# A change to a kernel

A Trainium2 kernel in raw Bass. Each change is traced through the code before it is run; then its result is given, and at the end why.

## The inputs

From the reference program:

~~~python
D_MODEL = 1024
BATCH = 1
SEQ = 1024
DEPTH = 1
DEC_BATCH = 8
DEC_SEQ = 8
PAST_LEN = 1024
PAGE_SIZE = 128
N_HEADS = 16
HEAD_DIM = 64
N_KV_HEADS = 4
GQA_GROUP = N_HEADS // N_KV_HEADS
WINDOW = 128
ATTN_BLOCK = WINDOW
Q_DIM = N_HEADS * HEAD_DIM
KV_DIM = N_KV_HEADS * HEAD_DIM
N_BUCKETS = 32
MAX_EXACT = N_BUCKETS // 2
MAX_DISTANCE = 128
D_CONV = D_MODEL
CONV_WIDTH = 31
N_GROUPS = 4
EXPERTS_PER_GROUP = 8
N_EXPERTS = N_GROUPS * EXPERTS_PER_GROUP
TOP_K = 2
D_EXPERT = 256
MOE_BLOCK = 128
EPS = 1e-6
IN_DIM = 2 * D_CONV + Q_DIM + 2 * KV_DIM + 2 * D_MODEL
SPLITS = [D_CONV, 2 * D_CONV, 2 * D_CONV + Q_DIM, 2 * D_CONV + Q_DIM + KV_DIM,
          2 * D_CONV + Q_DIM + 2 * KV_DIM, 2 * D_CONV + Q_DIM + 2 * KV_DIM + D_MODEL]
kernel_name = "hybrid_conformer_swa_hmoe_step"
_drawn_inputs = setup_inputs
def setup_inputs(seed: int = 0) -> dict:
    key = jax.random.key(seed)
    ks = jax.random.split(key, 28)
    def nrm(k, shape, scale):
        return jax.random.normal(k, shape, jnp.float32) * scale
    return {
        "x_prompt": nrm(ks[0], (BATCH, SEQ, D_MODEL), 1.0),
        "x_sample": nrm(ks[1], (DEC_BATCH, DEC_SEQ, D_MODEL), 1.0),
        "state_conv": nrm(ks[2], (DEC_BATCH, CONV_WIDTH - 1, D_CONV), 0.5),
        "cache_k": nrm(ks[3], (DEC_BATCH, WINDOW, N_KV_HEADS, HEAD_DIM), 1.0),
        "cache_v": nrm(ks[4], (DEC_BATCH, WINDOW, N_KV_HEADS, HEAD_DIM), 1.0),
        "norm_attn_g": 1.0 + nrm(ks[5], (D_MODEL,), 0.05),
        "w_in": nrm(ks[6], (D_MODEL, IN_DIM), D_MODEL ** -0.5),
        "q_norm_g": 1.0 + nrm(ks[7], (HEAD_DIM,), 0.05),
        "k_norm_g": 1.0 + nrm(ks[8], (HEAD_DIM,), 0.05),
        "rel_bias": nrm(ks[9], (N_BUCKETS, N_HEADS), 0.5),
        "attn_sinks": nrm(ks[10], (N_HEADS,), 0.5),
        "w_dw": nrm(ks[11], (CONV_WIDTH, D_CONV), CONV_WIDTH ** -0.5),
        "b_dw": nrm(ks[12], (D_CONV,), 0.02),
        "conv_ln_g": 1.0 + nrm(ks[13], (D_CONV,), 0.05),
        "conv_ln_b": nrm(ks[14], (D_CONV,), 0.02),
        "w_conv_out": nrm(ks[15], (D_CONV, D_MODEL), D_CONV ** -0.5),
        "b_conv_out": nrm(ks[16], (D_MODEL,), 0.02),
        "w_attn_out": nrm(ks[17], (Q_DIM, D_MODEL), Q_DIM ** -0.5),
        "w_out": nrm(ks[18], (D_MODEL, D_MODEL), D_MODEL ** -0.5),
        "norm_ffn_g": 1.0 + nrm(ks[19], (D_MODEL,), 0.05),
        "w_grp": nrm(ks[20], (D_MODEL, N_GROUPS), D_MODEL ** -0.5),
        "b_grp": nrm(ks[21], (N_GROUPS,), 0.01),
        "w_router": nrm(ks[22], (D_MODEL, N_EXPERTS), D_MODEL ** -0.5),
        "b_router": nrm(ks[23], (N_EXPERTS,), 0.01),
        "w_gate": nrm(ks[24], (N_EXPERTS, D_MODEL, D_EXPERT), D_MODEL ** -0.5),
        "w_up": nrm(ks[25], (N_EXPERTS, D_MODEL, D_EXPERT), D_MODEL ** -0.5),
        "w_down": nrm(ks[26], (N_EXPERTS, D_EXPERT, D_MODEL), D_EXPERT ** -0.5),
    }
def setup_inputs(seed=0):
    import zlib
    import numpy as np
    out = dict(_drawn_inputs(seed))
    spreads = {}
    factors = {'q_norm_g': 2.931,
     'attn_sinks': 7.774,
     'conv_ln_b': 3.376,
     'b_grp': 23.667,
     'b_router': 2.704}
    for name, (base, spread) in spreads.items():
        noise = np.random.default_rng([zlib.crc32(name.encode()), seed]).standard_normal(out[name].shape)
        drawn = base * np.exp(spread * noise) if base else spread * noise
        out[name] = jnp.asarray(drawn.astype(out[name].dtype))
    for name, factor in factors.items():
        out[name] = (out[name] * factor).astype(out[name].dtype)
    return out
~~~

## The kernel

This version passes the check below. Parts that the changes do not touch are left out, as marked.

~~~python
from contextlib import ExitStack
import numpy as np
import concourse.bass as bass
from concourse import mybir
F32 = mybir.dt.float32
F16 = mybir.dt.float16
I32 = mybir.dt.int32
U32 = mybir.dt.uint32
ALU = mybir.AluOpType
ACT = mybir.ActivationFunctionType
AX = mybir.AxisListType
ds = bass.ds
P = 128
D = 1024
KC = D // P
SEQ = 1024
NSEQ, DSEQ = 8, 8
T = SEQ + NSEQ * DSEQ
NT = SEQ // P
TT = NT + 1
TP = TT * P
THIRD = 364
TM = 3 * THIRD
TS = NSEQ * DSEQ
HS = TS // 2
SU = 8
HD, NH, NKV = 64, 16, 4
GQ = NH // NKV
KVW = NKV * HD
QKVW = D + 2 * KVW
WIN = 128
SW = WIN + HS
NB = 32
RW = 383
COPIES = 32
TAPS = 31
HIST = TAPS - 1
SLEN = HIST + DSEQ
GLU_W = HIST + SEQ + NSEQ * SLEN
COL_A, COL_B, COL_Q, COL_GA, COL_GB = 0, D, 2 * D, 2 * D + QKVW, 3 * D + QKVW
IN_DIM = 4 * D + QKVW
NG, EPG = 4, 8
# ... lines 43 to 48 stand in the diff
RP = 8 + NE
EPS = 1e-6
NEG = -1.0e30
S_X, S_W, S_H = 64.0, 128.0, 32.0
UNSCALE = 1.0 / (S_X * S_W)
class OnChip:
    pass
def mm3(pe, out, stat, mov, start, stop):
    pe.matmul(out, stat[0], mov[0], start=start, stop=False)
    pe.matmul(out, stat[0], mov[1], start=False, stop=False)
    return pe.matmul(out, stat[1], mov[0], start=False, stop=stop)
def rows_on_partitions(ap, count, width):
    return bass.AP(tensor=ap.tensor, offset=ap.offset, ap=[[0, count], [1, width]])
def high_weights(g):
    return g.big[:, 0:KC * QKVW // 2].bitcast(F16).rearrange("p (k n) -> p k n", k=KC)
def attention_phase(nc, sem, g, A):
    with ExitStack() as c:
        def sb(name, shape, dt):
            return c.enter_context(nc.sbuf_tensor(name, shape, dt))
        def ps(name, shape, dt):
            return c.enter_context(nc.psum_tensor(name, shape, dt))
        w_h, w_l = high_weights(g), g.w_qkv_l
        lent_h, lent_l = (buf[:].rearrange("p k n -> p (k n)").bitcast(F32) for buf in (g.oT_h, g.oT_l))
        x_in = lent_h[:, 0:4 * D].rearrange("p (a n) -> p a n", a=4)
        xg = lent_l[:, 0:2 * D].rearrange("p (a n) -> p a n", a=2)
# ... lines 74 to 122 left out
        w_high, w_low, sum_done, mean_done, rstd_done, xg_done, xT_done, x_high, xT_free = (
            sem("n_" + n) for n in ("w_high", "w_low", "sum", "mean", "rstd", "xg", "xT", "high", "xT_free"))
# ... lines 125 to 201 left out
        def _(pool):
# ... lines 203 to 218 left out
            for i0 in range(0, P, COPIES):
                pool.dma_start(bias[i0:i0 + COPIES],
                               bass.AP(tensor=A["dist_dram"].tensor, offset=P - 1 - i0,
# ... lines 222 to 230 left out
            for b4 in range(4):
                for r in range(GQ):
                    row = (b4 * GQ + r) * DSEQ
                    for own, first, count in ((0, 0, WIN), (1, WIN + b4 * DSEQ, DSEQ)):
                        pool.dma_start(g.s_bias[row:row + DSEQ, :, first:first + count],
                                       bass.AP(tensor=A["dist_dram"].tensor, offset=r * RW + P - 1 + own * WIN,
                                               ap=[[NH * RW - 1, DSEQ], [GQ * RW, NKV], [1, count]])).then_inc(sbias_ld, 16)
                    pool.dma_start(g.s_nsink[row:row + DSEQ, :],
                                   bass.AP(tensor=A["attn_sinks"].tensor, offset=r,
                                           ap=[[0, DSEQ], [GQ, NKV]]),
                                   allow_slow_non_contiguous=True).then_inc(ssnk_ld, 16)
            with pool.Fori(2, TT) as t:
# ... lines 243 to 246 left out
        def _(act):
# ... lines 248 to 255 left out
            def x_turned(t):
                act.wait_ge(xT_done, t + 1)
# ... lines 258 to 274 left out
            def split_qkv(t):
# ... lines 276 to 279 left out
                for half in range(2):
                    r = slice(half * HD, (half + 1) * HD)
# ... lines 282 to 352 left out
            with act.Fori(1, NT - 1) as t:
# ... lines 354 to 357 left out
        def _(dve):
# ... lines 359 to 361 left out
            dve.tensor_tensor(by_dist[:], psP[0:NH, 0:RW], mask[:], ALU.add).then_inc(dist_done, 1)
            def x_scale(t):
                dve.wait_ge(sum_done, t + 1)
                dve.tensor_scalar(x_ms[:, t:t + 1], x_ss[:, t:t + 1], 1.0 / D, EPS, ALU.mult, ALU.add).then_inc(mean_done, 1)
                dve.wait_ge(rstd_done, t + 1)
                dve.scalar_tensor_tensor(xg[:, t % 2], x_in[:, t % 4], x_rstd[:, t:t + 1], x_gain,
# ... lines 368 to 376 left out
            def mean_squares(t):
                dve.wait_ge(sq_done, t + 1)
                dve.tensor_reduce(ss[:], sq[:].rearrange("p (h d) -> p h d", d=HD), AX.X, ALU.add).then_inc(ss_done, 1)
                dve.wait_ge(ss_done, t + 1)
                dve.tensor_scalar(ms[:], ss[:], 1.0 / HD, EPS, ALU.mult, ALU.add).then_inc(ms_done, 1)
# ... lines 382 to 399 left out
            def split_qkv(t):
# ... lines 401 to 404 left out
                for half in range(2):
                    r = slice(half * HD, (half + 1) * HD)
# ... lines 407 to 411 left out
            def logits(t, grp, lo):
                n, s = 4 * t + grp, grp % 2
                dve.wait_ge(s_done, n + 1)
                dve.scalar_tensor_tensor(prob[:, s, :, lo:], psS[:, s, :, lo:], 1.0 / (S_X * S_X * 8.0),
                                         bias[:, grp * GQ:(grp + 1) * GQ, lo:], op0=ALU.mult,
                                         op1=ALU.add).then_inc(s_free, 1)
# ... lines 418 to 425 left out
            def denominator(t, grp):
# ... lines 427 to 429 left out
                dve.tensor_tensor(dent[:, s], den[:, s], esk[:, s], ALU.add).then_inc(dent_done, 1)
# ... lines 431 to 474 left out
            dve.memset(g.oT_h[:, :, T:TP], 0.0).then_inc(setup_done, 1)
            dve.memset(g.oT_l[:, :, T:TP], 0.0).then_inc(setup_done, 1)
# ... lines 477 to 507 left out
            with dve.Fori(1, NT) as t:
# ... lines 509 to 514 left out
        def _(pe):
# ... lines 516 to 519 left out
            def x_turn(t):
# ... lines 521 to 523 left out
                for k in range(KC):
                    last = pe.transpose(psT[:, k, :], xg[:, t % 2, k * P:(k + 1) * P], g.ident[:])
                last.then_inc(xT_done, 1)
            def early_pieces(t, pair):
                pe.wait_ge(w_low, 2 * pair + 2)
                for nb in range(3):
                    cols = slice(nb * 512, (nb + 1) * 512)
# ... lines 531 to 535 left out
            def half_piece(t, nb, half):
                if half == 0:
                    pe.wait_ge(proj_free, 3 * t + nb)
                cols = slice(nb * 512, (nb + 1) * 512)
# ... lines 540 to 653 left out
            with pe.Fori(1, NT - 1) as t:
# ... lines 655 to 661 left out
def conv_phase(nc, sem, g, A):
    with ExitStack() as c:
        def sb(name, shape, dt):
            return c.enter_context(nc.sbuf_tensor(name, shape, dt))
# ... lines 666 to 724 left out
        def sample_oT(buf, r):
            rows = slice((r % 2) * HD, (r % 2 + 1) * HD)
            return buf[rows, :, SEQ:SEQ + TS].rearrange("d (a g e) n -> d a g e n", a=2, e=2)[:, :, :, r // 2]
# ... lines 728 to 760 left out
        def _(sp):
# ... lines 762 to 765 left out
            sp.sem_inc(w_ld, 16 * W32)
            with sp.Fori(W32, NP) as n:
# ... lines 768 to 771 left out
        def _(pool):
            pool.wait_ge(setup, 1)
            with pool.Fori(0, KC) as k:
# ... lines 775 to 791 left out
        def _(act):
# ... lines 793 to 803 left out
            def first_taps(k, p):
                act.wait_ge(glu_done, 2 * k + 1)
                act.wait_ge(even_done, k)
                act.sem_inc(taps_go, 1)
# ... lines 808 to 811 left out
                act.sem_inc(taps_go, 1)
                act.activation(y_odd, glu[:, p, 1:1 + SEQ], ACT.Copy,
                               scale=taps[:, ds(k, 1), 1:2].rearrange("p a b -> p (a b)")).then_inc(odd_done, 1)
            def sample_taps(k, p):
                act.wait_ge(glu_done, 2 * k + 2)
                act.sem_inc(taps_go, 1)
# ... lines 818 to 903 left out
            with act.Fori(1, KC // 2) as u:
# ... lines 905 to 944 left out
        def _(dve):
            dve.memset(glu[:, :, 0:HIST], 0.0).then_inc(setup, 1)
            dve.memset(ones[:], 1.0 / D).then_inc(setup, 1)
            dve.sem_inc(w_low, W32 - 1)
            dve.sem_inc(glu_free, 2)
# ... lines 950 to 954 left out
            def gated(i):
                dve.wait_ge(ex_mm, 2 * i + 2)
                dve.wait_ge(gb_out, i + 1)
                dve.scalar_tensor_tensor(thirds(gate_b[:]), thirds(gate_b[:]), 1.0, psa[:, :, 0:THIRD], op0=ALU.add,
                                         op1=ALU.mult).then_inc(v_out, 1)
            def chunk(k, p):
# ... lines 961 to 963 left out
                dve.scalar_tensor_tensor(glu[:, p, HIST:HIST + SEQ], th[:, 0:SEQ], 1.0, a_s[:, 0:SEQ],
                                         op0=ALU.add, op1=ALU.mult).then_inc(glu_done, 1)
                seqs = glu[:, p, HIST + SEQ:].rearrange("p (b n) -> p b n", b=NSEQ)
                dve.scalar_tensor_tensor(seqs[:, :, HIST:], th[:, SEQ:T].rearrange("p (b i) -> p b i", b=NSEQ), 1.0,
                                         a_s[:, SEQ:T].rearrange("p (b i) -> p b i", b=NSEQ),
                                         op0=ALU.add, op1=ALU.mult).then_inc(glu_done, 1)
            def sample_operands():
                for a in range(2):
                    rows = slice(a * HD, (a + 1) * HD)
                    dve.wait_ge(s_q_high, a + 1)
                    dve.scalar_tensor_tensor(s_qT_l[rows], ps_q[:, a], g.gq64[0:HD, 0:1], s_qT_h[rows],
                                             op0=ALU.mult, op1=ALU.subtract).then_inc(s_q_low, 1)
                dve.wait_ge(s_kn_high, 2)
                for a in range(2):
                    rows = slice(a * HD, (a + 1) * HD)
                    dve.scalar_tensor_tensor(s_kn_l[rows], ps_k[:, a], S_X, s_kn_h[rows],
# ... lines 980 to 989 left out
            def sample_softmax():
                for grp in range(NKV):
                    dve.wait_ge(s_mm, grp + 1)
                    dve.scalar_tensor_tensor(s_p[:, 2 * grp:2 * grp + 2], ps_s[:, grp % 2], 1.0 / (S_X * S_X * 8.0),
                                             g.s_bias[:, grp:grp + 1].to_broadcast([P, 2, SW]),
                                             op0=ALU.mult, op1=ALU.add).then_inc(s_logit, 1)
# ... lines 996 to 1006 left out
                dve.memset(y[:, :, T:TM], 0.0).then_inc(setup, 1)
# ... lines 1008 to 1010 left out
                dve.tensor_tensor(s_st[:, 5], s_st[:, 3], s_st[:, 4], ALU.add).then_inc(s_stat, 1)
# ... lines 1012 to 1036 left out
            def conv(k, p, u, first=False):
                seqs = glu[:, p, HIST + SEQ:].rearrange("p (b n) -> p b n", b=NSEQ)
                y_p = row(y, k)[:, 0:SEQ]
                y_s = row(y, k)[:, SEQ:T]
# ... lines 1041 to 1043 left out
                for j in range(2, TAPS):
# ... lines 1045 to 1048 left out
                    dve.scalar_tensor_tensor(y_j, glu[:, p, j:j + SEQ], tap, y_j, op0=ALU.mult,
                                             op1=ALU.add).then_inc(tap_done, 1)
# ... lines 1051 to 1061 left out
                dve.tensor_reduce(y_s, prods, AX.X, ALU.add).then_inc(tap_done, 1)
                dve.wait_ge(tap_done, NTAP * k + TAPS - 2)
                dve.tensor_tensor(y_p, y_p, y_odd, ALU.add).then_inc(tap_done, 1)
                dve.wait_ge(tap_done, NTAP * k + NTAP)
                dve.sem_inc(glu_free, 1)
# ... lines 1067 to 1083 left out
            with dve.Fori(1, KC // 2) as u:
# ... lines 1085 to 1101 left out
            dve.tensor_scalar(thirds(var), psb[:, :, 0:THIRD], EPS, None, ALU.add).then_inc(v_done, 1)
# ... lines 1103 to 1109 left out
            dve.tensor_scalar(var, var, -0.5, 1.5, ALU.mult, ALU.add).then_inc(r_done, 1)
# ... lines 1111 to 1113 left out
            def swish_low(k):
                dve.wait_ge(zi, k + 1)
                dve.wait_ge(zt, k + 1)
                dve.scalar_tensor_tensor(row(y, k), slot(work, k), 1.0, slot(work2, k), op0=ALU.add,
# ... lines 1118 to 1139 left out
        def _(pe):
            def product(n, pos, out, done, by_col, some=(0, 1, 2)):
                pe.wait_ge(w_low, n + W32)
                for s in some:
                    cols = slice(s * THIRD, (s + 1) * THIRD)
# ... lines 1145 to 1155 left out
            def half(j):
                return slice(HD * (j // 2), HD * (j // 2) + HD)
# ... lines 1158 to 1165 left out
            def sample_scores():
# ... lines 1167 to 1169 left out
                for grp in range(NKV):
                    r, heads = half(grp), slice(32 * (grp % 2), 32 * (grp % 2) + 32)
# ... lines 1172 to 1196 left out
            def sample_values():
# ... lines 1198 to 1200 left out
                for u in range(SU):
                    grp, h = u // 2, u % 2
                    cols = slice(grp * HD, (grp + 1) * HD)
                    for b4 in range(4):
                        rows = slice(32 * b4, 32 * b4 + 32)
                        mm3(pe, ps_o[rows, u], (s_pT_h[:, u, rows], s_pT_l[:, u, rows]),
                            (s_v_h[:, 4 * h + b4, cols], s_v_l[:, 4 * h + b4, cols]), True, False)
                        last = mm3(pe, ps_o[rows, u], (s_pn_h[:, u, rows], s_pn_l[:, u, rows]),
# ... lines 1209 to 1252 left out
            with pe.Fori(1, KC // 2) as u:
# ... lines 1254 to 1283 left out
def merge_phase(nc, sem, g, A):
    with ExitStack() as c:
        def sb(name, shape, dt):
            return c.enter_context(nc.sbuf_tensor(name, shape, dt))
# ... lines 1288 to 1325 left out
        def _(pool):
            by_chunk = A["gates"].rearrange("(i j) p n -> j p i n", i=2)
            with pool.Fori(0, KC) as j:
# ... lines 1329 to 1337 left out
        def _(act):
            act.sem_inc(out_a, 3)
# ... lines 1340 to 1355 left out
            with act.Fori(0, KC - 2) as j:
# ... lines 1357 to 1360 left out
            with act.Fori(KC - 2, KC) as j:
# ... lines 1362 to 1365 left out
        def _(dve):
            dve.memset(g.mT_h[:, :, TM:TP], 0.0).then_inc(lo, 1)
            dve.memset(g.mT_l[:, :, TM:TP], 0.0).then_inc(lo, 1)
            dve.sem_inc(g_used, 2)
            dve.sem_inc(w_low, 2)
            dve.sem_inc(w_free, 2)
# ... lines 1372 to 1380 left out
            def step(j, s):
# ... lines 1382 to 1384 left out
                dve.scalar_tensor_tensor(slot(u, n), gate_cols(j, 0, s), 1.0, slot(conv, n), op0=ALU.add,
                                         op1=ALU.mult).then_inc(u_done, 1)
                dve.wait_ge(u_done, n + 1)
                dve.scalar_tensor_tensor(slot(m, n), gate_cols(j, 1, s), UNSCALE, slot(u, n), op0=ALU.mult,
                                         op1=ALU.add).then_inc(m_done, 1)
# ... lines 1390 to 1392 left out
            def chunk(j):
# ... lines 1394 to 1397 left out
                dve.sem_inc(g_used, 1)
            with dve.Fori(0, KC - 2) as j:
                low(j)
                chunk(j)
            with dve.Fori(KC - 2, KC) as j:
                chunk(j)
        @block.tensor
        def _(pe):
            with pe.Fori(0, KC) as j:
                with pe.Fori(0, 3) as s:
# ... lines 1408 to 1416 left out
                pe.sem_inc(w_free, 1)
def ffn_phase(nc, sem, g, A):
    with ExitStack() as c:
        def sb(name, shape, dt):
            return c.enter_context(nc.sbuf_tensor(name, shape, dt))
        def ps(name, shape, dt):
            return c.enter_context(nc.psum_tensor(name, shape, dt))
        GU = 2 * DE
        HK = KC // 2
        W_GU, W_DN = KC * GU, 2 * D
        wo_h, wo_l = g.wo_h, g.wo_l
        xnT_f = g.xnT[:].rearrange("p a k n -> p (a k n)").bitcast(F32)
        big_f = g.big[:]
        gu32_a = sb("e_gu32", [P, 2, KC, GU], F32)
        d32_a = sb("e_d32", [P, 2, 2, D], F32)
        gu32 = [gu32_a[:, 0], gu32_a[:, 1]] + [s[:, 0:W_GU].rearrange("p (k n) -> p k n", k=KC) for s in (xnT_f, big_f)]
        d32 = [d32_a[:, 0], d32_a[:, 1]] + [s[:, W_GU:W_GU + W_DN].rearrange("p (k n) -> p k n", k=2)
                                            for s in (xnT_f, big_f)]
        gu = sb("e_gu", [P, 2, 2, KC, GU], F16)
        d = sb("e_d", [P, 2, 2, 2, D], F16)
        gu_h, gu_l, d_h, d_l = gu[:, 0], gu[:, 1], d[:, 0], d[:, 1]
        rest = W_GU + W_DN
        xg = xnT_f[:, rest:rest + 2 * D].rearrange("p (a n) -> p a n", a=2)
        th, sg, hid = (xnT_f[:, rest + 2 * D + i * DE:rest + 2 * D + (i + 1) * DE] for i in range(3))
        hT = xnT_f[:, rest + 2 * D + 3 * DE:rest + 2 * D + 4 * DE].bitcast(F16).rearrange("p (a k n) -> p a k n", a=2, k=2)
        hT_h, hT_l = hT[:, 0], hT[:, 1]
# ... lines 1443 to 1448 stand in the diff
        r_l = sb("o_r_l", [P, KC, RP], F16)
        rb = sb("o_rb", [P, RP], F32)
        hn = sb("o_hn", [P, 2, D], F32)
        y_o = hn
        room = sb("o_room", [P, W_GU + W_DN], F32)
        gu32.append(room[:, 0:W_GU].rearrange("p (k n) -> p k n", k=KC))
        d32.append(room[:, W_GU:].rearrange("p (k n) -> p k n", k=2))
        x_in = room[:, 0:3 * D].rearrange("p (a n) -> p a n", a=3)
        gain = room[:, 3 * D:4 * D]
        hnT_f = room[:, 4 * D:5 * D]
        hnT = hnT_f.bitcast(F16).rearrange("p (a k n) -> p a k n", a=2, k=KC)
        hnT_h, hnT_l = hnT[:, 0], hnT[:, 1]
        small = room[:, 5 * D:]
        lg = small[:, 0:TT * RP].rearrange("p (t n) -> p t n", n=RP)
        oh = small[:, TT * RP:TT * RP + 8 * NE].rearrange("p (k t n) -> p k t n", k=2, n=NE)
        picked = small[:, TT * RP + 8 * NE:TT * RP + 16 * NE].rearrange("p (k t n) -> p k t n", k=2, n=NE)
        em = picked[:, 0].rearrange("p t (g e) -> p t g e", g=NG)
        es = small[:, TT * RP + 16 * NE:TT * RP + 16 * NE + TT * EPG].rearrange("p (t n) -> p t n", n=EPG)
        r32 = hnT_f[:, 0:KC * RP].rearrange("p (k n) -> p k n", k=KC)
        ss = sb("o_ss", [P, 1], F32)
        ms = sb("o_ms", [P, 1], F32)
        rstd = sb("o_rstd", [P, 1], F32)
        iota = sb("r_iota", [P, NE], F32)
        upper = sb("r_upper", [P, P], F32)
# ... lines 1473 to 1476 left out
        gix = sb("r_gix", [P, TT, 8], U32)
# ... lines 1478 to 1481 left out
        eix = sb("r_eix", [P, TT, 8], U32)
# ... lines 1483 to 1491 left out
        base = sb("r_base", [P, 2, TT], F32)
        dest = sb("r_dest", [P, 2, TT], U32)
        pair = sb("r_pair", [P, 2, TT, 2], F32)
        ctl = sb("r_ctl", [1, NBLK + NOV + 1], I32)
        cnt = gain[0:1, 0:5 * NE].rearrange("p (a n) -> p a n", a=5)
        cnt_i = gain[0:1, 5 * NE:6 * NE + 2].bitcast(I32)
        late = gain[0:1, 7 * NE:7 * NE + 4 * NOV].rearrange("p (a n) -> p a n", a=4)
        cmp = hnT_f[0:1, 0:NOV * NE].rearrange("p (b n) -> p b n", b=NOV)
        psH = ps("o_psH", [P, 2, D], F32)
        psT = ps("o_psT", [P, KC, P], F32)
        psM = ps("o_psM", [P, 512], F32)
        psN = ps("o_psN", [P, 512], F32)
        psR = psM[:, 0:TT * NE].rearrange("p (t n) -> p t n", n=NE)
        psC = psH[:, 1, 0:NE]
        psX = psN[:, 0:2 * P].rearrange("p (k n) -> p k n", k=2)
        psL = psN[:, 2 * P:2 * P + RP]
        psG = psH[:, 0].rearrange("p (a n) -> p a n", a=2)
        psY = psH[:, 1]
        r_ld, rb_ld, gain_ld, iota_ld, upper_ld, unused_st = (
            sem("o_" + n) for n in ("r_ld", "rb_ld", "gain_ld", "iota_ld", "upper_ld", "unused_st"))
        x_ld = (sem("o_x_ld0"), sem("o_x_ld1"), sem("o_x_ld2"))
        mm, h_done, sum_done, mean_done, rstd_done, hn_done, hn_st, h_st = (
            sem("o_" + n) for n in ("mm", "h", "sum", "mean", "rstd", "hn", "hn_st", "h_st"))
        T_done, T_high, T_low, l_mm, l_done, r_cut = (
            sem("o_" + n) for n in ("T", "T_high", "T_low", "l_mm", "l", "r_cut"))
        picked_done = sem("r_picked")
# ... lines 1518 to 1523 stand in the diff
        d_ld = tuple(sem("e_d_ld" + n) for n in "abcdx")
        xg_ld = (sem("e_xg_ld0"), sem("e_xg_ld1"))
        y_st = (sem("e_y_st0"), sem("e_y_st1"))
        gu_high, gu_low = (sem("e_gu_high0"), sem("e_gu_high1")), (sem("e_gu_low0"), sem("e_gu_low1"))
        d_high, d_low = sem("e_d_high"), sem("e_d_low")
        xT_done, xT_high, xT_low, gu_mm, th_done, sg_done, hid_done = (
            sem("e_" + n) for n in ("xT", "xT_high", "xT_low", "gu_mm", "th", "sg", "hid"))
        hT_done, hT_high, hT_low, y_mm, y_out = (sem("e_" + n) for n in ("hT", "hT_high", "hT_low", "y_mm", "y_out"))
        idx_done, idx_y_done = sem("e_idx"), sem("e_idx_y")
        block = c.enter_context(nc.Block())
        halves = (slice(0, HK), slice(HK, KC))
        BATCHES = ((0, 4), (4, 7), (7, TT))
        PICKS = (1, 2, 4)
        MARKS = (1, 3, 6)
        def staged(i, v=0):
            if i < 7:
                return ((0, 16), (1, 16), (0, 32), (1, 32), (2, 16), (3, 16), (4, 16))[i]
            f = (i - 7) % 4
            return f, 16 * (v + (i - 7) // 4) + (48 if f < 2 else 32)
        def token(b):
            return pairs.bitcast(U32)[:, ds(b, 1), 0]
        def weight(b):
            return pairs[:, ds(b, 1), 1]
        def rounds(eng):
# ... lines 1548 to 1550 left out
        def _(sp):
# ... lines 1552 to 1556 left out
            def store_h(t):
                sp.wait_ge(h_done, t + 1)
                sp.dma_start(A["y_all"][t * P:(t + 1) * P, :], x_in[:, t % 3]).then_inc(h_st, 16)
# ... lines 1560 to 1566 left out
                    sp.wait_ge(d_low, used)
                sp.dma_start(d32[f], A["w_dn"][b].rearrange("p (k n) -> p k n", k=2)).then_inc(d_ld[f], 16)
            load_x(0)
            sp.dma_start(r32, A["w_rt"]).then_inc(r_ld, 16)
            sp.dma_start(gain, rows_on_partitions(A["norm_ffn_g"], P, D)).then_inc(gain_ld, 16)
            load_x(1)
            sp.dma_start(rb[:], rows_on_partitions(A["b_rt"], P, RP)).then_inc(rb_ld, 16)
            load_x(2)
            sp.dma_start(iota[:], A["c_iota"]).then_inc(iota_ld, 16)
            sp.dma_start(upper[:], A["c_upper"]).then_inc(upper_ld, 16)
            sp.dma_start(A["pair_dram"].rearrange("(p n) a -> p (n a)", p=P), A["c_unused"]).then_inc(unused_st, 16)
            load_expert(0, 0, 0)
            load_expert(1, 1, 0)
            for t in range(TT):
                store_h(t)
                if t + 3 < TT:
                    load_x(t + 3)
                if t == 4:
                    load_expert(2, 0, 1)
                if t == 6:
                    load_expert(3, 1, 2)
            sp.wait_ge(mm, TT)
            load_expert(4, 2, 0)
            load_expert(5, 3, 0)
            by_column = A["pair_dram"].rearrange("(p n) a -> n p a", p=P)
# ... lines 1592 to 1597 stand in the diff
                col = sp.value_load(ctl[0:1, NBLK + i:NBLK + i + 1], min_val=0, max_val=NCOL - 1)
                sp.dma_start(pairs[:, NE + 2 * i + 1], by_column[ds(col, 1)].rearrange("n p a -> (n p) a")).then_inc(late_ld, 16)
            sp.wait_ge(h_st, 16 * TT)
            sp.wait_ge(l_mm, TT)
            load_expert(6, 4, 0)
            for b in range(7, 12):
                load_expert(b, (b - 7) % 4, b - 3 if b > 10 else b - 4)
            def load_any(b, f):
                e = sp.value_load(ctl[0:1, ds(b, 1)], min_val=0, max_val=NE - 1)
                for half in range(2):
                    sp.wait_ge(gu_low[half], b - 3)
                    sp.dma_start(gu32[f][:, halves[half]].rearrange("p k n -> p (k n)"),
                                 A[("w_gu0", "w_gu1")[half]][ds(e, 1)].rearrange("a p n -> (a p) n")).then_inc(gu_ld[f][half], 16)
                sp.wait_ge(d_low, b - 3)
                sp.dma_start(d32[f].rearrange("p k n -> p (k n)"),
                             A["w_dn"][ds(e, 1)].rearrange("a p n -> (a p) n")).then_inc(d_ld[f], 16)
            with sp.Fori(1, few) as v:
                for q in range(4):
                    load_any(4 * v + 8 + q, (q + 1) % 4)
        @block.gpsimd
        def _(pool):
            def root(t):
                pool.wait_ge(mean_done, t + 1)
                pool.wait_ge(hn_done, t)
                pool.tensor_tensor(rstd[:], ms[:], g.neg_half[:, 0:1], ALU.pow).then_inc(rstd_done, 1)
            def store_hn(t):
                pool.wait_ge(hn_done, t + 1)
                pool.wait_ge(hn_st, 16 * t)
                pool.dma_start(A["hn_dram"][t * P:(t + 1) * P, :], hn[:, t % 2]).then_inc(hn_st, 16)
            def scatter_pairs(n):
                pool.wait_ge(slots_done, n + 1)
                for t in range(*BATCHES[n]):
                    rows = P if t < NT else TS
                    for k in range(2):
# ... lines 1632 to 1651 stand in the diff
                pool.sem_inc(scatter_go, 1)
# ... lines 1653 to 1658 stand in the diff
            pool.wait_ge(unused_st, 16)
            for t in range(TT):
                root(t)
                store_hn(t)
                if t == 6:
                    scatter_pairs(0)
            scatter_pairs(1)
            scatter_pairs(2)
            pool.wait_ge(hn_st, 16 * TT)
# ... lines 1668 to 1695 stand in the diff
            def turned(t):
                act.wait_ge(T_done, t + 1)
                act.wait_ge(l_mm, t)
                act.activation(hnT_h, psT[:], ACT.Copy, scale=S_X).then_inc(T_high, 1)
            def squares(t):
                act.wait_ge(h_done, t + 1)
                act.wait_ge(mean_done, t)
                if t > 1:
                    act.wait_ge(hn_st, 16 * (t - 1))
                act.activation(hn[:, t % 2], x_in[:, t % 3], ACT.Square, accum_out=ss[:]).then_inc(sum_done, 1)
            def exps(n):
                a, b = BATCHES[n]
                act.wait_ge(gexp, PICKS[n])
                act.activation(gex[:, a:b], gex[:, a:b], ACT.Exp).then_inc(gexp_out, 1)
                act.wait_ge(eexp, PICKS[n])
                act.activation(ratio[:, a:b], ratio[:, a:b], ACT.Exp).then_inc(eexp_out, 1)
            def cut(load, p, half):
                f, need = load
                act.wait_ge(gu_ld[f][half], need)
                act.activation(gu_h[:, p, halves[half]], gu32[f][:, halves[half]], ACT.Copy,
                               scale=S_W).then_inc(gu_high[half], 1)
            def cut_down(load, p):
                f, need = load
                act.wait_ge(d_ld[f], need)
                act.activation(d_h[:, p], d32[f], ACT.Copy, scale=S_W).then_inc(d_high, 1)
            def rows(b, p):
                act.wait_ge(xT_done, b + 1)
                act.activation(xT_h[:, p], psT[:], ACT.Copy, scale=S_X).then_inc(xT_high, 1)
            def gate(b, p):
                act.wait_ge(gu_mm, b + 1)
                act.wait_ge(sg_done, b)
                act.activation(th, psG[:, p, 0:DE], ACT.Tanh, scale=0.5 * UNSCALE).then_inc(th_done, 1)
            def hidden(b):
                act.wait_ge(hT_done, b + 1)
                act.wait_ge(y_mm, b)
                act.activation(hT_h, psX, ACT.Copy, scale=0.5 * UNSCALE * UNSCALE * S_H).then_inc(hT_high, 1)
# ... lines 1732 to 1738 stand in the diff
                gate(b, p)
                cut(staged(i + 2, v), p, 0)
                if not first or p:
                    result(b - 1, 1 - p, u if p else u - 1, first)
                rows(b + 2, p)
                hidden(b)
                cut(staged(i + 2, v), p, 1)
                if not first or p:
                    cut_down(staged(i + 1, v), 1 - p)
            act.wait_ge(r_ld, 16)
            act.activation(r_h[:], r32, ACT.Copy, scale=S_W).then_inc(r_cut, 1)
            for t in range(TT):
                if t:
                    turned(t - 1)
                squares(t)
                if t == 1:
                    cut(staged(0), 0, 0)
                    cut(staged(0), 0, 1)
                if t == 2:
                    cut_down(staged(0), 0)
                    cut(staged(1), 1, 0)
                if t == 3:
                    cut(staged(1), 1, 1)
                    cut_down(staged(1), 1)
# ... lines 1763 to 1768 left out
            rows(0, 0)
            rows(1, 1)
            for i in range(6):
                body(i, i, 0, i // 2, i < 2)
            few = rounds(act)
            with act.Fori(0, few) as v:
                for i in range(6, 10):
                    body(4 * v + i, i, v, 2 * v + i // 2)
            b, u = 4 * few + 6, 2 * few + 3
# ... lines 1778 to 1780 left out
            cut_down(staged(7, few), 1)
# ... lines 1782 to 1786 left out
        def _(dve):
# ... lines 1788 to 1792 left out
            def residual(t):
                dve.wait_ge(mm, t + 1)
                dve.wait_ge(x_ld[t % 3], 16 * (t // 3 + 1))
                dve.scalar_tensor_tensor(x_in[:, t % 3], psH[:, t % 2], UNSCALE, x_in[:, t % 3], op0=ALU.mult,
                                         op1=ALU.add).then_inc(h_done, 1)
            def mean(t):
                dve.wait_ge(sum_done, t + 1)
                dve.tensor_scalar(ms[:], ss[:], 1.0 / D, EPS, ALU.mult, ALU.add).then_inc(mean_done, 1)
# ... lines 1801 to 1807 left out
            def logits(t):
                dve.wait_ge(l_mm, t + 1)
                dve.scalar_tensor_tensor(lg[:, t], psL, UNSCALE, rb[:], op0=ALU.mult, op1=ALU.add).then_inc(l_done, 1)
            def pick(a, b):
# ... lines 1812 to 1822 left out
                done(dve.tensor_tensor(goh[:, a:b], iota[:, 0:NG].unsqueeze(1).to_broadcast([P, w, NG]),
# ... lines 1824 to 1826 left out
                done(dve.tensor_reduce(es[:, a:b], em[:, 0:w].rearrange("p t g e -> p t e g"), AX.X, ALU.add))
# ... lines 1828 to 1834 left out
            def mark(a, b):
                w, o = b - a, 3 if a == 7 else 0
                done(dve.tensor_copy(eid[:, :, a:b], eix[:, a:b, 0:2].rearrange("p t k -> p k t")))
                done(dve.scalar_tensor_tensor(eid[:, :, a:b], eid[:, :, a:b], float(NG),
                                              gi[:, a:b].unsqueeze(1).to_broadcast([P, 2, w]), op0=ALU.mult, op1=ALU.add))
                for k in range(2):
                    last = dve.tensor_tensor(oh[:, k, o:o + w], iota[:, 0:NE].unsqueeze(1).to_broadcast([P, w, NE]),
                                             eid[:, k, a:b].unsqueeze(2).to_broadcast([P, w, NE]), ALU.is_equal)
                done(last)
                last = dve.tensor_tensor(both[:, a:b], oh[:, 0, o:o + w], oh[:, 1, o:o + w], ALU.add)
# ... lines 1845 to 1848 left out
            def sum_before(n):
                b = BATCHES[n][0]
                dve.wait_ge(both_done, MARKS[n - 1])
                done(dve.tensor_reduce(prior_f[:], both[:, 0:b].rearrange("p t e -> p e t"), AX.X, ALU.add))
                dve.tensor_copy(prior[:, n - 1], prior_f[:]).then_inc(both_done, 1)
            def shares(n):
                a, b = BATCHES[n]
                dve.wait_ge(gexp_out, n + 1)
                done(dve.tensor_reduce(den[:, 0, a:b], gex[:, a:b], AX.X, ALU.add))
                dve.wait_ge(eexp_out, n + 1)
                done(dve.scalar_tensor_tensor(den[:, 1, a:b], ratio[:, a:b], 1.0, den[:, 0, a:b], op0=ALU.add,
# ... lines 1860 to 1865 left out
            def slots(n):
# ... lines 1867 to 1878 left out
                done(dve.tensor_reduce(rank[:, :, a:b], picked[:, :, 0:w], AX.X, ALU.add))
                done(dve.tensor_copy(rank_i[:, :, a:b], rank[:, :, a:b]))
                done(dve.tensor_scalar(level[:, :, a:b], rank_i[:, :, a:b], 7, None, ALU.arith_shift_right))
                done(dve.scalar_tensor_tensor(base[:, :, a:b], level[:, :, a:b], float(NE - P * NCOL), eid[:, :, a:b],
                                              op0=ALU.mult, op1=ALU.add))
                dve.scalar_tensor_tensor(dest[:, :, a:b], rank[:, :, a:b], float(NCOL), base[:, :, a:b], op0=ALU.mult,
                                         op1=ALU.add).then_inc(slots_done, 1)
            def control():
# ... lines 1887 to 1889 left out
                done(dve.tensor_scalar(cnt_i[:, 0:NE], psC[0:1], 1.0, float(BLK - 1), ALU.max, ALU.add))
# ... lines 1891 to 1893 left out
                done(dve.tensor_tensor_scan(cnt[:, 1], one[:], cnt[:, 0], 0.0, ALU.mult, ALU.add))
                done(dve.tensor_tensor(cnt[:, 2], cnt[:, 1], cnt[:, 0], ALU.subtract))
                which = iota[0:1, 0:NOV]
                done(dve.tensor_tensor(cmp, cnt[:, 1].unsqueeze(1).to_broadcast([1, NOV, NE]),
                                       which.unsqueeze(2).to_broadcast([1, NOV, NE]), ALU.is_le))
                done(dve.tensor_reduce(late[:, 0], cmp, AX.X, ALU.add))
                done(dve.tensor_tensor(cmp, iota[0:1].unsqueeze(1).to_broadcast([1, NOV, NE]),
                                       late[:, 0].unsqueeze(2).to_broadcast([1, NOV, NE]), ALU.is_equal))
                done(dve.tensor_tensor(cmp, cmp, cnt[:, 2].unsqueeze(1).to_broadcast([1, NOV, NE]), ALU.mult))
                done(dve.tensor_reduce(late[:, 1], cmp, AX.X, ALU.add))
                done(dve.tensor_tensor(late[:, 1], which, late[:, 1], ALU.subtract))
                done(dve.scalar_tensor_tensor(late[:, 1], late[:, 1], float(NE), late[:, 0], op0=ALU.mult, op1=ALU.add))
                done(dve.tensor_scalar(late[:, 1], late[:, 1], float(NE), float(NCOL - 1), ALU.add, ALU.min))
                done(dve.tensor_scalar(late[:, 0], late[:, 0], float(NE - 1), None, ALU.min))
                dve.tensor_copy(ctl[:, 0:NE], iota[0:1])
# ... lines 1909 to 1911 left out
                done(dve.tensor_scalar(cnt_i[:, NE:NE + 1], cnt[:, 1, NE - 1:NE], 13.0, None, ALU.add))
# ... lines 1913 to 1922 left out
            def rows(b, p):
# ... lines 1924 to 1926 left out
            def gate(b, p):
                dve.wait_ge(th_done, b + 1)
                dve.scalar_tensor_tensor(sg, th, 1.0, psG[:, p, 0:DE], op0=ALU.add, op1=ALU.mult).then_inc(sg_done, 1)
# ... lines 1930 to 1936 left out
            def body(b, i, first=False):
# ... lines 1938 to 1940 left out
                rows(b + 2, p)
# ... lines 1942 to 1993 left out
            dve.memset(xg, 0.0).then_inc(xg_zero, 1)
            control()
            rows(0, 0)
            rows(1, 1)
            for i in range(6):
                body(i, i, i == 0)
            few = rounds(dve)
            with dve.Fori(0, few) as v:
                for i in range(6, 10):
                    body(4 * v + i, i)
            b = 4 * few + 6
# ... lines 2005 to 2010 left out
        def _(pe):
            def quarter(t, i):
                cols = slice(i // 2 * 512, (i // 2 + 1) * 512)
# ... lines 2014 to 2021 left out
                for k in range(KC):
                    last = pe.transpose(psT[:, k, :], hn[:, t % 2, k * P:(k + 1) * P], g.ident[:])
                last.then_inc(T_done, 1)
            def route(t):
                pe.wait_ge(T_low, t + 1)
                pe.wait_ge(l_done, t)
                for k in range(KC):
                    last = mm3(pe, psL, (hnT_h[:, k, :], hnT_l[:, k, :]), (r_h[:, k, :], r_l[:, k, :]), k == 0,
                               k == KC - 1)
                last.then_inc(l_mm, 1)
            def ranks(n):
                a, b = BATCHES[n]
                pe.wait_ge(both_done, MARKS[n])
                for t in range(a, b):
                    if n:
                        pe.matmul(psR[:, t], ones[:], prior[:, n - 1], start=True, stop=False)
                    for s in range(a, t):
                        pe.matmul(psR[:, t], ones[:], both[:, s], start=s == 0, stop=False)
                    last = pe.matmul(psR[:, t], upper_h[:], both[:, t], start=t == 0, stop=True)
                last.then_inc(rank_mm, 1)
            def totals():
                a, b = BATCHES[-1]
                pe.matmul(psC, ones[:], prior[:, 1], start=True, stop=False)
                for s in range(a, b):
# ... lines 2046 to 2052 stand in the diff
                last.then_inc(xT_done, 1)
            def gate_up(b, p, first=False):
                pe.wait_ge(gu_low[0], b + 1)
                pe.wait_ge(gu_low[1], b + 1)
                pe.wait_ge(xT_low, b + 1)
                if not first:
                    pe.wait_ge(hid_done, b - 1)
                for k in range(KC):
                    last = mm3(pe, psG[:, p], (xT_h[:, p, k, :], xT_l[:, p, k, :]),
                               (gu_h[:, p, k], gu_l[:, p, k]), k == 0, k == KC - 1)
                last.then_inc(gu_mm, 1)
            def turn_hidden(b):
                pe.wait_ge(hid_done, b + 1)
                pe.wait_ge(hT_low, b)
                for k in range(2):
                    last = pe.transpose(psX[:, k, :], hid[:, k * P:(k + 1) * P], g.ident[:])
                last.then_inc(hT_done, 1)
            def down(b, p):
                pe.wait_ge(d_low, b + 1)
                pe.wait_ge(hT_low, b + 1)
                pe.wait_ge(y_out, b)
                for n in range(2):
                    cols = slice(n * 512, (n + 1) * 512)
                    for k in range(2):
                        last = mm3(pe, psY[:, cols], (hT_h[:, k, :], hT_l[:, k, :]),
# ... lines 2078 to 2110 left out
            few = rounds(pe)
            with pe.Fori(0, few + 1) as v:
# ... lines 2113 to 2118 left out
            b = 4 * few + 6
# ... lines 2120 to 2126 left out
def program(nc, arrays, debug=None):
    A = dict(arrays)
    A["dist_dram"] = nc.dram_tensor("dist_dram", [COPIES * NH, RW], F32).ap()
    A["gates"] = nc.dram_tensor("gates", [2 * KC, P, TM], F32).ap()
    A["hn_dram"] = nc.dram_tensor("hn_dram", [TP, D], F32).ap()
    A["pair_dram"] = nc.dram_tensor("pair_dram", [P * NCOL, 2], F32).ap()
    g = OnChip()
    with ExitStack() as c:
        def sb(name, shape, dt, ctx=c):
            return ctx.enter_context(nc.sbuf_tensor(name, shape, dt))
        held = []
        def sem(name):
            held.append(nc.alloc_semaphore(name=name))
            return held[-1]
# ... lines 2141 to 2184 left out
def unused_slots():
    pairs = np.zeros((P * NCOL, 2), np.float32)
    pairs[:, 0] = np.full(P * NCOL, T, np.uint32).view(np.float32)
    return pairs.reshape(P, -1)
def layout(x_prompt, x_sample, state_conv, cache_k, cache_v, norm_attn_g, w_in, q_norm_g, k_norm_g, rel_bias,
# ... lines 2190 to 2194 left out
    x_all[SEQ:T] = x_sample.reshape(TS, D)
    def chunks(w):
        return w.reshape(KC, P, -1, P).transpose(2, 1, 0, 3).reshape(-1, P, KC * P)
    def by_channel(v):
        return v.reshape(KC, P).T
# ... lines 2200 to 2213 left out
    return {k: np.ascontiguousarray(v) for k, v in {
# ... lines 2215 to 2219 left out
        "stateT": state_conv.transpose(2, 0, 1), "tapsT": w_dw.T.reshape(KC, P, TAPS).transpose(1, 0, 2),
# ... lines 2221 to 2229 left out
OUTPUTS = {"y_all": (TP, D), "sc_prompt": (D, HIST), "ck_prompt": (WIN, KVW), "cv_prompt": (WIN, KVW),
           "sc_sample": (D, NSEQ, HIST), "ck_sample": (NSEQ, WIN, KVW), "cv_sample": (NSEQ, WIN, KVW)}
def kernel(**inputs):
# ... lines 2233 to 2241 left out
    y = r["y_all"]
    kv = (WIN, NKV, HD)
    return (y[0:SEQ].reshape(1, SEQ, D), y[SEQ:T].reshape(NSEQ, DSEQ, D), r["sc_prompt"].T.reshape(1, HIST, D),
# ... lines 2245 to 2247 left out
~~~

## The check

Each version is built for the chip and then run in the instruction-level simulator with its race detector on. The run must end, and the outputs must be finite and agree with the reference within bounds. A version can fail by a data race, a semaphore race, a deadlock, NaN or inf, wrong values, a read of memory that it has not written, or a refusal by the build. The simulator fills memory that was never written with NaN and refuses most reads of bytes that still belong to an earlier tile. The race detector takes semaphore waits and drains, with what follows from them, as order. Queue order serves between TensorE's matmuls and transposes, except in the row-tile case below; on another engine it does not order a compute instruction's write after an earlier compute instruction's read, whatever the distance. It also counts as data races, when nothing orders them, two engines on one PSUM bank and 32-partition quadrant, reads included; two matmuls from different row tiles of one tiling mode into one bank and quadrant; and two Pool instructions in which different Q7 cores both read or both write the same 16 partitions, the cores being counted from each operand's start partition. A wait on an engine's compute instruction covers its earlier compute instructions. Most reads of SBUF or PSUM bytes last written under another tensor's name are refused, padding included.

## Change 1, to the kernel above

~~~diff
--- before.py
+++ after.py
@@ -43,6 +43,7 @@
 NE = NG * EPG
 DE = 256
 BLK = 128
+LOW = 96
 NOV = 16
 NBLK = NE + 2 * NOV
 NCOL = (T + BLK - 1) // BLK * NE + 1
@@ -1443,6 +1444,8 @@
         xT = big_f[:, rest:rest + 2 * D].bitcast(F16).rearrange("p (b a k n) -> p b a k n", b=2, a=2, k=KC)
         xT_h, xT_l = xT[:, 0], xT[:, 1]
         pairs = big_f[:, rest + 2 * D:rest + 2 * D + 2 * NBLK].rearrange("p (b a) -> p b a", a=2)
+        pairs_up = sb("e_pairs_up", [BLK - LOW, NE, 2], F32)
+        nobody = sb("e_nobody", [BLK - LOW, 1], U32)
         idx = sb("e_idx", [P, 2], U32)
         idx_y = sb("e_idx_y", [P, 2], U32)
         r_h = sb("o_r_h", [P, KC, RP], F16)
@@ -1518,6 +1521,7 @@
         step, gexp, gexp_out, eexp, eexp_out, both_done, rank_mm, slots_done, toks, scat, ctl_done = (
             sem("r_" + n) for n in ("step", "gexp", "gexp_out", "eexp", "eexp_out", "both", "rank_mm", "slots", "toks",
                                     "scat", "ctl"))
+        up_ld, nobody_done = sem("e_up_ld"), sem("e_nobody")
         pairs_ld, late_ld, xg_zero, all_out = sem("e_pairs_ld"), sem("e_late_ld"), sem("e_xg_zero"), sem("e_all_out")
         gather_go, scatter_go = sem("e_gather_go"), sem("e_scatter_go")
         gu_ld = tuple((sem("e_gu_ld0" + n), sem("e_gu_ld1" + n)) for n in "abcdx")
@@ -1592,6 +1596,7 @@
             sp.dma_start(pairs[:, NE:].rearrange("p b a -> p (b a)"), A["c_unused"][:, 0:4 * NOV]).then_inc(late_ld, 16)
             sp.wait_ge(scat, 16 * 2 * TT)
             sp.dma_start(pairs[:, 0:NE], A["pair_dram"].rearrange("(p n) a -> p n a", p=P)[:, 0:NE]).then_inc(pairs_ld, 16)
+            sp.dma_start(pairs_up[:], A["pair_dram"].rearrange("(p n) a -> p n a", p=P)[LOW:BLK, 0:NE]).then_inc(up_ld, 16)
             few = rounds(sp)
             sp.wait_ge(late_ld, 16)
             for i in range(NOV):
@@ -1632,20 +1637,42 @@
                         pool.indirect_dma_start(out=A["pair_dram"],
                                                 out_offset=bass.IndirectOffsetOnAxis(ap=dest[0:rows, k, t:t + 1], axis=0),
                                                 in_=pair[0:rows, k, t, :], in_offset=None).then_inc(scat, 16)
-            def gather(b, p, u, first=False):
-                if not first:
-                    pool.wait_ge(xg_ld[p], 16 * u)
+            def own_tokens(b):
+                return ((slice(0, LOW), pairs.bitcast(U32)[0:LOW, b, 0:1]),
+                        (slice(LOW, BLK), pairs_up[:].bitcast(U32)[:, b, 0:1]))
+            def gather_own(b):
+                p, u = b % 2, b // 2
+                if b > 1:
+                    pool.wait_ge(xg_ld[p], 32 * u)
+                    pool.wait_ge(xT_done, b - 1)
+                for rows, tokens in own_tokens(b):
+                    pool.indirect_dma_start(out=xg[rows, p], out_offset=None, in_=A["hn_dram"],
+                                            in_offset=bass.IndirectOffsetOnAxis(ap=tokens, axis=0),
+                                            bounds_check=T - 1, oob_is_err=False).then_inc(xg_ld[p], 16)
+            def scatter_own(b):
+                p, u = b % 2, b // 2
+                if b > 1:
+                    pool.wait_ge(y_st[p], 32 * u)
+                pool.wait_ge(y_out, b + 1)
+                for rows, tokens in own_tokens(b):
+                    pool.indirect_dma_start(out=A["y_all"], out_offset=bass.IndirectOffsetOnAxis(ap=tokens, axis=0),
+                                            in_=y_o[rows, p], in_offset=None, compute_op=ALU.add,
+                                            bounds_check=T - 1, oob_is_err=False).then_inc(y_st[p], 16)
+            def gather(b, p, u):
+                pool.wait_ge(xg_ld[p], 32 * u)
                 pool.tensor_copy(idx[:, p:p + 1], token(b)).then_inc(idx_done, 1)
                 pool.wait_ge(idx_done, b + 1)
-                if not first:
-                    pool.wait_ge(xT_done, b - 1)
+                pool.wait_ge(xT_done, b - 1)
                 pool.sem_inc(gather_go, 1)
                 pool.indirect_dma_start(out=xg[:, p], out_offset=None, in_=A["hn_dram"],
                                         in_offset=bass.IndirectOffsetOnAxis(ap=idx[:, p:p + 1], axis=0),
                                         bounds_check=T - 1, oob_is_err=False).then_inc(xg_ld[p], 16)
-            def scatter(b, p, u, first=False):
-                if not first:
-                    pool.wait_ge(y_st[p], 16 * u)
+                pool.wait_ge(xg_ld[p], 32 * u + 16)
+                pool.indirect_dma_start(out=xg[LOW:BLK, p], out_offset=None, in_=A["hn_dram"],
+                                        in_offset=bass.IndirectOffsetOnAxis(ap=nobody[:, 0:1], axis=0),
+                                        bounds_check=T - 1, oob_is_err=False).then_inc(xg_ld[p], 16)
+            def scatter(b, p, u):
+                pool.wait_ge(y_st[p], 32 * u)
                 pool.tensor_copy(idx_y[:, p:p + 1], token(b)).then_inc(idx_y_done, 1)
                 pool.wait_ge(idx_y_done, b + 1)
                 pool.wait_ge(y_out, b + 1)
@@ -1653,6 +1680,11 @@
                 pool.indirect_dma_start(out=A["y_all"],
                                         out_offset=bass.IndirectOffsetOnAxis(ap=idx_y[:, p:p + 1], axis=0),
                                         in_=y_o[:, p], in_offset=None, compute_op=ALU.add,
+                                        bounds_check=T - 1, oob_is_err=False).then_inc(y_st[p], 16)
+                pool.wait_ge(y_st[p], 32 * u + 16)
+                pool.indirect_dma_start(out=A["y_all"],
+                                        out_offset=bass.IndirectOffsetOnAxis(ap=nobody[:, 0:1], axis=0),
+                                        in_=y_o[LOW:BLK, p], in_offset=None, compute_op=ALU.add,
                                         bounds_check=T - 1, oob_is_err=False).then_inc(y_st[p], 16)
             pool.iota(pair[:].bitcast(U32)[:, :, :, 0], [[0, 2], [P, TT]], base=0, channel_multiplier=1).then_inc(toks, 1)
             pool.wait_ge(toks, 1)
@@ -1668,28 +1700,32 @@
             pool.wait_ge(h_st, 16 * TT)
             pool.wait_ge(xg_zero, 1)
             pool.wait_ge(pairs_ld, 16)
-            gather(0, 0, 0, True)
-            gather(1, 1, 0, True)
-            gather(2, 0, 1)
-            gather(3, 1, 1)
-            gather(4, 0, 2)
-            gather(5, 1, 2)
-            scatter(0, 0, 0, True)
-            gather(6, 0, 3)
-            scatter(1, 1, 0, True)
-            gather(7, 1, 3)
-            scatter(2, 0, 1)
+            pool.wait_ge(up_ld, 16)
+            for b in range(6):
+                gather_own(b)
+            scatter_own(0)
+            gather_own(6)
+            scatter_own(1)
+            gather_own(7)
+            scatter_own(2)
+            for b in range(8, NE):
+                gather_own(b)
+                scatter_own(b - 5)
+            pool.iota(nobody[:], [[0, 1]], base=T, channel_multiplier=0).then_inc(nobody_done, 1)
+            pool.sem_inc(idx_done, NE)
+            pool.sem_inc(idx_y_done, NE - 5)
             few = rounds(pool)
+            pool.wait_ge(nobody_done, 1)
             pool.wait_ge(late_ld, 16 * NOV + 16)
-            with pool.Fori(0, few) as v:
+            with pool.Fori(NE // 4 - 2, few) as v:
                 for q in range(4):
                     gather(4 * v + 8 + q, q % 2, 2 * v + 4 + q // 2)
                     scatter(4 * v + 3 + q, (q + 1) % 2, 2 * v + (q + 3) // 2)
             for q in range(5):
                 scatter(4 * few + 3 + q, (q + 1) % 2, 2 * few + (q + 3) // 2)
-            pool.wait_ge(y_st[0], 32 * few + 64)
+            pool.wait_ge(y_st[0], 64 * few + 128)
             pool.sem_inc(all_out, 1)
-            pool.wait_ge(y_st[1], 32 * few + 64)
+            pool.wait_ge(y_st[1], 64 * few + 128)
             pool.sem_inc(all_out, 1)
         @block.scalar
         def _(act):
@@ -1732,7 +1768,7 @@
             def result(b, p, u, first=False):
                 act.wait_ge(y_mm, b + 1)
                 if not first:
-                    act.wait_ge(y_st[p], 16 * u)
+                    act.wait_ge(y_st[p], 32 * u)
                 act.activation(y_o[:, p], psY, ACT.Copy, scale=weight(b)).then_inc(y_out, 1)
             def body(b, i, v, u, first=False):
                 p = i % 2
@@ -2046,7 +2082,7 @@
                     last = pe.matmul(psC, ones[:], both[:, s], start=False, stop=s == b - 1)
                 last.then_inc(rank_mm, 1)
             def turn(b, p, u):
-                pe.wait_ge(xg_ld[p], 16 * u + 16)
+                pe.wait_ge(xg_ld[p], 32 * u + 32)
                 pe.wait_ge(xT_low, b)
                 for k in range(KC):
                     last = pe.transpose(psT[:, k, :], xg[:, p, k * P:(k + 1) * P], g.ident[:])
~~~

### Trace

1. The diff, hunk by hunk.
 - `LOW = 96`.
 - New SBUF tensors `pairs_up` [32, 32, 2] F32 and `nobody` [32, 1] U32.
 - New semaphores `up_ld` and `nobody_done`.
 - A second SP load, of `pair_dram` rows 96..127, into `pairs_up`.
 - `gather_own` and `scatter_own` with static block numbers and two indirect DMAs each. The looped `gather` and `scatter` get a second DMA, indexed by `nobody`.
 - The Pool schedule: blocks 0..31 unrolled, an iota, two `sem_inc`s, `Fori(NE // 4 - 2, few)`, and final waits of `64 * few + 128`.
 - `result` waits `y_st[p]` at `32 * u`; `turn` waits `xg_ld[p]` at `32 * u + 32`.

2. Contents of `pairs_up`. `pair_dram` viewed as `"(p n) a -> p n a"` with `[LOW:BLK, 0:NE]` has shape [32, 32, 2], the destination's shape. Row j of `pairs_up` is slot row 96+j, and `xg[96:128, p]` takes one token per row from it, so the pairing is right. The load follows `sp.wait_ge(scat, 16 * 2 * TT)`, and unused slots were filled through `unused_st`. Pool waits `up_ld` at 16 before the first use. The writer is the DMA under that name, and all bytes are written.

3. Static token operands. `pairs.bitcast(U32)[0:LOW, b, 0:1]` is [96, 1], and `pairs_up[:].bitcast(U32)[:, b, 0:1]` is [32, 1]. They match 96 and 32 rows of `xg` or `y_o`, with the same one-column form as `dest[0:rows, k, t:t + 1]`. Does anything overwrite `pairs` while a DMA reads it? SP's later writes go to columns `NE + 2 * i + 1`, that is 33, 35 and up; columns 0..31 stay. Issue is from GpSimd, where the Trainium skill's DMA page puts indirect DMAs.

4. `xg_ld` counts.
 - b=0: no wait, two DMAs, `xg_ld[0]` reaches 32; `turn(0)` waits 32.
 - b=2: p=0, u=1, waits 32 and `xT_done` 1, meaning turn 0 is over; then 64, and turn 2 waits 64.
 - b=17: p=1, u=8, waits 256 and `xT_done` 16, which is turn 15 done.
 - b=31: u=15, waits 480, ends at 512.

 Two DMAs in flight share one semaphore here, which the skill's DMA page warns about. Each consumer waits for the sum of both, and block b+2 cannot add until turn b is done, so no partial or foreign count meets a wait. The two DMAs write partitions 0..95 and 96..127, disjoint. The dve memset of `xg` is covered by `xg_zero`.

5. `y_st` counts. `scatter_own(0)` waits `y_out` 1 and leaves `y_st[0]` at 32. `result` for block 2 has u=1 and waits 32, so `y_o[:, 0]` is rewritten only after both halves have landed. `scatter_own(26)` has u=13 and waits 416. The scaling is uniform, so `result` with its printed `u if p else u - 1` stays right.

6. Can accumulating DMAs collide in `y_all`? The skill says an accumulate beside another access to the same bytes can lose a write. The two halves of one block hold different ranks of one expert, and a token's two picks (`eix[:, a:b, 0:2]`) are two different experts, so their tokens differ. Unused tokens equal T=1088 and are skipped by `bounds_check=T - 1`. Blocks b and b-1 overlap in time, as scatter b only waits for b-2. `eid` is `eix * NG + gi`, so neighbouring ids lie in different groups, and a token's two experts share its group; neighbours are disjoint. Late blocks sit at 33, 35 and so on, with unused blocks between them, and 33 waits for 31. The collision question closes on addresses.

7. Hand-over to the looped forms. The unrolled part gathers 0..31 and scatters 0..26 (b=31 gives 26). `sem_inc(idx_done, 32)` then `gather(32)` adds 1, and it waits 33. `sem_inc(idx_y_done, 27)` then `scatter(27)` adds 1, and it waits 28. Both meet exactly.

 With v=6, q=0: gather b=32, p=0, u=16, waits `xg_ld[0]` 512, which is 16 even blocks of 32. The first DMA takes it to 528, the wait of 528 follows, and the `nobody` DMA takes it to 544; `turn` waits 32*16+32=544. Scatter b=27, p=1, u=13, waits `y_st[1]` 416, as blocks 1..25 odd give 13*32. q=3 gives b=30, p=0, u=15: right.

8. Trip count. Can `few` be below 6, leaving static gathers beyond the consumers' blocks? Late blocks take every second slot, and `cnt[:, 1, NE - 1]` plus 13.0 feeds the round count; the shift after it is left out. (E+13)>>1 fits the layout: E=0 gives 6, E=16 gives 14, and 4*14+8=64=`NBLK`. At 6 the engines process 4*6+8=32 blocks, exactly `NE`. The Pool loop is then `Fori(6, 6)`, zero trips, and the tail scatters 27..31. The printed lines do not show how an empty `Fori` is built; an ordinary loop skips it, leaving a small residual risk.

9. Final waits. Blocks 4few+8, half per parity, give (2few+4)*32 = 64few+128. For few=6 that is 512, which scatters 30 and 31 reach through their second DMA.

10. `nobody`. The iota writes 1088 in 32 rows, step 0, count 1; `pool.wait_ge(nobody_done, 1)` comes before the loop and the tail. All those rows exceed `T - 1`, so the extra DMA moves nothing, though it names `xg[96:128]` or `y_o[96:128]`; the waits of `32 * u + 16` order it after the full DMA. Pool compute operands, including the iota, all start at partition 0, so no different cores meet on one 16-partition group.

11. Dropped lines. `gather_own` omits the `idx` copy, its wait and `sem_inc(gather_go, 1)`. The copy served a register-addressed token, and a static index needs none. No printed line waits on `gather_go` or `scatter_go`. `hn_st` at `16 * TT`, `h_st` and `xg_zero` remain ahead of the first gather.

12. Space and semaphores. SBUF grows by 260 bytes per partition plus padding; the total cannot be formed as `OnChip` buffers are left out. Two semaphores are added, and their total is likewise not printed.

13. Weighing. The riskiest new access is the pair of accumulating DMAs in flight on `y_all`; distinct tokens within an expert and `pool.wait_ge(y_st[p], 32 * u)` close it. The counts agree from the first block to the last. What remains is the empty loop and unseen totals, so the forecast is that the version passes.

Verdict before the run: it passes the check (chance of passing: 80 in 100).

### Result

The version deadlocked.

~~~text
DeadlockException: Deadlock detected!
simulate(): machine quiescent with 5 timeline(s) still parked — deadlock:
  The program has branches, so an instruction said to be still to come may never run.
  Core 0: PL is stuck at I-9037 (EventSemaphore, just before kernel.py:1667): e_xT (Sem168) is 32 and must be >= 33. Everything found on this core that adds to it has run; PE I-11449 (Matmult, kernel.py:2088) is the last in program order.
  Core 0: DVE is stuck at I-11587 (EventSemaphore, just after kernel.py:1971): barrier_Pool_Activation_PE_DVE_SP_release (Sem97) is 0 and must be >= 1. PL I-11592 (EventSemaphore) would add 4, but comes 85 instructions after I-9037, where PL is stuck.
  Core 0: SP is stuck at I-11589 (EventSemaphore): barrier_Pool_Activation_PE_DVE_SP_release (Sem97) is 0 and must be >= 1. PL I-11592 (EventSemaphore) would add 4, but comes 85 instructions after I-9037, where PL is stuck.
  Core 0: PE is stuck at I-11585 (EventSemaphore, just after kernel.py:60): barrier_Pool_Activation_PE_DVE_SP_release (Sem97) is 0 and must be >= 1. PL I-11592 (EventSemaphore) would add 4, but comes 85 instructions after I-9037, where PL is stuck.
  Core 0: ACT is stuck at I-12016 (FusedRegOps, just before kernel.py:1772): e_y_st1 (Sem161) is 448 and must be >= 480. PL I-8962 (DMACopy, kernel.py:1680) adds 16 on each pass of its loop, and PL is stuck in that loop at I-9037; 9 more instructions would add to it.
~~~

## Trying a fix

PL waits for `e_xT` at 33, and only `gather(34)` asks for that. PE is past its last turn at 32, so 4*few+8 is 32 and `few` is 6. `Fori(NE // 4 - 2, few)` is then `Fori(6, 6)`, yet its body was entered: it gathered 32 and 33, scattered 27 and 28, and stuck at q=2. ACT's line agrees: `e_y_st1` is 448, the 14 odd blocks 1..27, and 480 needs scatter 29. The other lines wait for PL at the barrier. The raised lower bound set this off. The repair must keep the loop from being empty: hand over at block 28 and start at 5. A larger `few` could pass `NBLK`. The other printed loops over `few` have a pass at 6.

~~~diff
--- before.py
+++ after.py
@@ -1709,14 +1709,14 @@
             gather_own(7)
             scatter_own(2)
-            for b in range(8, NE):
+            for b in range(8, NE - 4):
                 gather_own(b)
                 scatter_own(b - 5)
             pool.iota(nobody[:], [[0, 1]], base=T, channel_multiplier=0).then_inc(nobody_done, 1)
-            pool.sem_inc(idx_done, NE)
-            pool.sem_inc(idx_y_done, NE - 5)
+            pool.sem_inc(idx_done, NE - 4)
+            pool.sem_inc(idx_y_done, NE - 9)
             few = rounds(pool)
             pool.wait_ge(nobody_done, 1)
             pool.wait_ge(late_ld, 16 * NOV + 16)
-            with pool.Fori(NE // 4 - 2, few) as v:
+            with pool.Fori(NE // 4 - 3, few) as v:
                 for q in range(4):
                     gather(4 * v + 8 + q, q % 2, 2 * v + 4 + q // 2)
~~~

At `few` 6 the loop runs once, gathering 28..31 and scattering 23..26; the tail scatters 27..31. `gather(28)` waits for `idx_done` 29 and `xg_ld[0]` 448, `scatter(23)` for `idx_y_done` 24 and `y_st[1]` 352, all met exactly. The final counts stay 512. Blocks 28..31 take all 128 tokens from `pairs`, so no row is lost. The new risk is a race report on the looped pairs of DMAs, whose ordered waits make it small. Chance of passing: 88 in 100.

The patched version passed the check.

The run confirms that the hand-over at block 28 ends the deadlock and that the outputs agree; the patched version was not run on a chip. The patch cures the fault for `few` of 6 or more, a floor the trace drew partly from a left-out shift. It gives up the static tokens and `pairs_up` for the gathers of blocks 28 to 31 and the scatters of blocks 23 to 26, which now use copied indices and wait for `late_ld`.

## Why change 1 failed

A `Fori` whose two bounds were equal still ran its body once. That rule follows from where Pool stopped, inside a loop whose range was empty; the code that tests a `Fori`'s bounds is not printed. Before the change Pool's loop started at 0, far below the smallest `few`, so the case could not arise. On a chip the built program would wait on the same unreachable count and hang (not run); the Trainium skill's hang page lists unsatisfiable waits as a cause.

The trace in hindsight. Step 8 went wrong. It reached "The Pool loop is then `Fori(6, 6)`, zero trips" and assumed that "an ordinary loop skips it", although, as it said itself, the printed lines do not show how an empty `Fori` is built. Step 13 then left "the empty loop" as a small residue.

Carrying the loop body through once at v=6, with PE already finished, would have shown that a single stray trip hangs. The printed code invited the question too: the other loops that end at `few` start at 0 or 1, well below the floor of 6 that step 8 itself computed, and the change alone puts a start on that floor.

Step 7 ran the v=6 numbers, but only as a legitimate trip. Step 9's total of 512 for the failing version holds only if the loop is skipped; in the patched version one trip from 5 gives the same total. Step 5's 13 * 32 = 416 and step 7's 528 and 544 for block 32 recompute correctly.

To carry over. When unrolling moves the start of a `Fori` with a runtime bound, compute the smallest bound and check that at least one trip remains; here a loop with equal bounds still ran its body.
